# A change to a kernel

A Trainium2 kernel in Tile. Each change is traced through the code before it is run; then its result is given, and at the end why.

## The inputs

From the reference program:

~~~python
D_MODEL = 1024
BATCH = 1
SEQ = 256
DEPTH = 1
ATTN_HEADS = 6
ATTN_HEAD_DIM = 64
ATTN_WIDTH = ATTN_HEADS * ATTN_HEAD_DIM
MOBA_BLOCK = 256
MOBA_TOPK = 3
MOBA_QUERY_CHUNK = 64
SSD_HEADS = 6
SSD_HEAD_DIM = 64
SSD_WIDTH = SSD_HEADS * SSD_HEAD_DIM
SSD_GROUPS = 2
SSD_STATE = 128
SSD_CONV = 4
SSD_CHUNK = 128
XBC_WIDTH = SSD_WIDTH + 2 * SSD_GROUPS * SSD_STATE
POOL_WINDOWS = (2, 4, 8, 16)
POOL_GROUPS = len(POOL_WINDOWS)
POOL_GROUP_DIM = 64
POOL_WIDTH = POOL_GROUPS * POOL_GROUP_DIM
MIX_WIDTH = ATTN_WIDTH + SSD_WIDTH + POOL_WIDTH
IN_PROJ_WIDTH = 3 * ATTN_WIDTH + SSD_WIDTH + XBC_WIDTH + SSD_HEADS + POOL_WIDTH
FFN_HIDDEN = ((8 * D_MODEL // 3 + 255) // 256) * 256
NORM_EPS = 1e-6
NEG_INF = -1e30
CTX_LEN = 256
GRID_W = 64
N_HEADS = 8
HEAD_DIM = 64
D_ATTN = N_HEADS * 2 * HEAD_DIM
D_HYENA = D_MODEL
SHORT_CONV = 3
FILTER_EMB = 33
FILTER_ORDER = 64
DECAY_TARGET = 1e-2
FAST_DECAY_PCT = 0.3
SLOW_DECAY_PCT = 1.5
D_FF = 2816
ROPE_THETA = 10000.0
def setup_inputs(seed=0):
    out = dict(first_inputs(seed))
    for name, value in second_inputs(seed + 1).items():
        if name != "x":
            out[name + "_2"] = value
    return out
def setup_inputs(seed=0):
    import zlib
    import numpy as np
    out = dict(_drawn_inputs(seed))
    spreads = {}
    factors = {'conv_b': 3.688,
     'b_ada_2': 3.528,
     'norm_g_2': 4.758,
     'hy_conv_b_2': 8.0,
     'filt_b1_2': 6.502,
     'filt_b2_2': 5.885,
     'filt_b3_2': 4.794,
     'filt_freq_2': 8.0,
     'lambda_k1_2': 8.0,
     'subln_g_2': 8.0}
    for name, (base, spread) in spreads.items():
        noise = np.random.default_rng([zlib.crc32(name.encode()), seed]).standard_normal(out[name].shape)
        drawn = base * np.exp(spread * noise) if base else spread * noise
        out[name] = jnp.asarray(drawn.astype(out[name].dtype))
    for name, factor in factors.items():
        out[name] = (out[name] * factor).astype(out[name].dtype)
    return out
~~~

## The kernel

This version passes the check below. Parts that the changes do not touch are left out, as marked.

~~~python
import math
from contextlib import ExitStack
import numpy as np
import concourse.bass as bass
import concourse.tile as tile
import concourse.bacc as bacc
from concourse import mybir
from concourse.bass_utils import run_bass_kernel_spmd
F32 = mybir.dt.float32
F32R = mybir.dt.float32r
I32 = mybir.dt.int32
AF = mybir.ActivationFunctionType
OP = mybir.AluOpType
AX = mybir.AxisListType
T = 256
DM = 1024
HID1 = 2816
HID2 = 2816
EPS = 1e-6
NEG = -1e30
LAM_INIT = 0.8 - 0.6 * math.exp(-0.3 * 0)
CHUNK = 256
WIN_BLOCKS = ([("xbc", i) for i in range(7)] + [("z", i) for i in range(3)] + [("p", i) for i in range(2)]
              + [("q", i) for i in range(3)] + [("k", i) for i in range(3)])
WIN_START = {"q": 0, "k": 384, "v": 768, "z": 1152, "xbc": 1536, "dt": 2432, "p": 2438}
def groups_of(npairs, per):
    out = []
    i = 0
    while i < npairs:
        n = min(per, npairs - i)
        out.append((i, n))
        i += n
    return out
class Cols:
    def __init__(self):
        self.n = 0
        self.at = {}
    def add(self, name, n):
        self.at[name] = (self.n, n)
        self.n += n
PARAMS = Cols()
for _name, _n in (("norm_ffn", 8), ("norm_g", 48), ("b_ada", 72),
                  ("conv_w", 28), ("conv_b", 7), ("ssd_norm", 3), ("pool_scale", 2), ("d_skip", 3),
                  ("hy_w", 72), ("hy_b", 24), ("hy_bias", 8), ("fb1", 1), ("fb2", 1), ("fb3", 1),
                  ("ffreq", 1), ("dt_bias", 6), ("a_log", 6), ("subln", 128)):
    PARAMS.add(_name, _n)
def cols(v):
    v = np.asarray(v, dtype=np.float32).reshape(-1, 128)
    return v.T
def rows(v):
    v = np.asarray(v).reshape(1, -1)
    return np.broadcast_to(v, (128, v.shape[1]))
def pad128(v):
    out = np.zeros((128, 1), np.float32)
    out[:v.shape[0], 0] = v
    return out
def kblocks(w):
    k, n = w.shape
    return w.reshape(k // 128, 128, n).transpose(1, 0, 2)
def chunked(w, width=CHUNK):
    k, n = w.shape
    return np.ascontiguousarray(
        w.reshape(k // 128, 128, n // width, width).transpose(2, 1, 0, 3))
def wide(w):
    k, n = w.shape
    return np.ascontiguousarray(
        w.reshape(2, k // 256, 128, n // 512, 512).transpose(3, 0, 2, 1, 4))
def down_groups(w, groups):
    return np.concatenate([wide(w[p0 * 256:(p0 + n) * 256]).reshape(-1) for p0, n in groups])
CAT_ORDER = (4, 5, 6, 7, 3, 0, 1, 2)
# ... lines 71 to 130 left out
def prep(i):
# ... lines 132 to 137 left out
    p = {
        "norm_ffn": cols(g["norm_ffn"]),
        "norm_g": cols(g["norm_g_2"]), "b_ada": cols(g["b_ada_2"]),
        "conv_w": cols(g["conv_w"]), "conv_b": cols(g["conv_b"]), "ssd_norm": cols(g["ssd_norm"]),
        "pool_scale": cols(g["pool_scale"]), "d_skip": cols(np.repeat(g["d_skip"].reshape(-1), 64)),
        "hy_w": cols(g["hy_conv_w_2"]), "hy_b": cols(g["hy_conv_b_2"]), "hy_bias": cols(g["hy_bias_2"]),
        "fb1": pad128(g["filt_b1_2"][0]), "fb2": pad128(g["filt_b2_2"][0]), "fb3": pad128(np.tile(g["filt_b3_2"][0], 2)),
        "ffreq": pad128(np.tile(g["filt_freq_2"][0], 2)), "dt_bias": rows(g["dt_bias"]), "a_log": rows(g["a_log"]),
# ... lines 146 to 155 left out
    a["w_v1"] = np.ascontiguousarray(kblocks(np.concatenate([w_in[:, 1024:1152], w_in[:, 2432:2438]], axis=1)))
    pw = np.zeros((128, 2, 128), np.float32)
    for q in range(4):
        o = 64 * (q % 2)
        pw[o:o + 64, q // 2, o:o + 64] = g["pool_w"][0, q]
    a["pool_w"] = pw
    a["w_out"] = wide(g["w_out"][0].reshape(8, 128, DM)[list(CAT_ORDER)].reshape(DM, DM))
    a["w_gu"] = chunked(g["w_gate_up"][0])
# ... lines 164 to 178 left out
def body(ctx, tc, A, out, dbg=None):
    nc = tc.nc
    V, S, P, PE = nc.vector, nc.scalar, nc.gpsimd, nc.tensor
    dbg = dbg or {}
    cst = ctx.enter_context(tc.tile_pool(name="cst", bufs=1))
    wp = ctx.enter_context(tc.tile_pool(name="wp", bufs=1))
    big = ctx.enter_context(tc.tile_pool(name="big", bufs=1))
    tmp = ctx.enter_context(tc.tile_pool(name="tmp", bufs=1))
    psp = ctx.enter_context(tc.tile_pool(name="psp", bufs=1, space=bass.MemoryType.PSUM))
    NB8 = 13
    def view(t, shape):
        n = 1
        for d_ in shape[1:]:
            n *= d_
        v = t[0:shape[0], 0:n]
        if len(shape) == 3:
            v = v.rearrange("p (a b) -> p a b", a=shape[1])
        elif len(shape) == 4:
            v = v.rearrange("p (a b c) -> p a b c", a=shape[1], b=shape[2])
        elif len(shape) == 5:
            v = v.rearrange("p (a b c d) -> p a b c d", a=shape[1], b=shape[2], c=shape[3])
        return v
    def new(pool, cap, shape, dt, name, tag, bufs):
        return view(pool.tile([128, cap], dt, name=name, tag=tag, bufs=bufs), shape)
    def s8(name, shape, dt=F32):
        return new(big, 2048, shape, dt, name, "s8", NB8)
    def t2(name, shape, dt=F32):
        return new(tmp, 512, shape, dt, name, "t2", 6)
    def t1(name, shape, dt=F32):
        return new(tmp, 256, shape, dt, name, "t1", 6)
    def stat_acc(name):
        return new(tmp, 256, [128, T], F32, name, "stat", 1)
    def tiny(name, shape):
        return new(tmp, 16, shape, F32, name, "tiny", 16)
    def mm_ps(name, shape):
        return new(psp, 512, shape, F32, name, "mm", 4)
    def sm_ps(name, shape):
        return new(psp, 512, shape, F32, name, "sm", 4)
    def show(name, ap):
        if name in dbg:
            nc.sync.dma_start(dbg[name], ap)
    def f(ap):
        return ap.bitcast(F32)
    x = s8("x", [128, 2, DM])
    ident = cst.tile([128, 128], F32, name="ident")
    prm = cst.tile([128, PARAMS.n], F32, name="prm")
    gmix = cst.tile([128, 8], F32, name="gmix")
    for tb in range(2):
        for c in range(2):
            nc.sync.dma_start(x[:, tb, c * 512:c * 512 + 512], A["x"][tb, :, c * 512:c * 512 + 512])
        if tb == 0:
            nc.sync.dma_start(ident, A["ident"])
            nc.sync.dma_start(gmix, A["gmix"])
    def pc(name, j=0, n=1):
        o, _ = PARAMS.at[name]
        return prm[:, o + j:o + j + n]
    ones = cst.tile([128, 128], F32, name="ones")
    V.memset(ones, 1.0)
    def split(src, hi, lo, eng=None):
        S.copy(hi, src)
        (eng or V).tensor_tensor(lo, src, f(hi), op=OP.subtract)
    def chunk(src, kb, w, eng=None, parts=2):
        raw = new(wp, 2048, [128, kb, w], F32, "raw", "raw", 3)
# ... lines 242 to 257 left out
        def get(k, c0, c1):
            i, kk = (0, k) if k < h0 else (1, k - h0)
            return his[i][:, kk, c0:c1], los[i][:, kk, c0:c1]
        return get
    def flat(name, off, kb, w=CHUNK):
        src = A[name]
        return bass.AP(tensor=src.tensor, offset=src.offset + off, ap=[[kb * w, 128], [w, kb], [1, w]])
    def mm3(ps, wpair, xpair, first, last):
        wh, wl = wpair
        xh, xl = xpair
        PE.matmul(ps, wh, xh, start=first, stop=False)
        PE.matmul(ps, wh, xl, start=False, stop=False)
        return PE.matmul(ps, wl, xh, start=False, stop=last)
    def fm_block(ps, get, c0, hh, hl, ks):
        for n, k in enumerate(ks):
            mm = mm3(ps, get(k, c0, c0 + 128), (hh(k), hl(k)), n == 0, n == len(ks) - 1)
        return mm
    def fm_pair(items, hh, hl, ks):
        for n, k in enumerate(ks):
            for ps, get, c0 in items:
                mm3(ps, get(k, c0, c0 + 128), (hh(k), hl(k)), n == 0, n == len(ks) - 1)
    def tm_block(ps, get, w, hh, hl, tb, ks):
        t0 = tb * 128
        for n, k in enumerate(ks):
            wh, wl = get(k, 0, w)
            xh, xl = hh(k)[:, t0:t0 + 128], hl(k)[:, t0:t0 + 128]
            PE.matmul(ps, xh, wh, start=n == 0, stop=False)
            PE.matmul(ps, xh, wl, start=False, stop=False)
            PE.matmul(ps, xl, wh, start=False, stop=n == len(ks) - 1)
    def wide_part(ps, get, hh, hl, tb, k0, n, first, last):
        t0 = tb * 128
        for i in range(n):
            wh, wl = get(i, 0, 512)
            xh, xl = hh(k0 + i)[:, t0:t0 + 128], hl(k0 + i)[:, t0:t0 + 128]
            PE.matmul(ps, xh, wh, start=first and i == 0, stop=False)
            PE.matmul(ps, xh, wl, start=False, stop=False)
            PE.matmul(ps, xl, wh, start=False, stop=last and i == n - 1)
    def kb_of(t):
        return lambda k: t[:, k, :]
    def rsqrt(y, m, n):
        mh = tiny("mh", [128, n])
        q = tiny("nq", [128, n])
        V.tensor_scalar(y.bitcast(I32), m.bitcast(I32), -0.5, 1597463007.0, op0=OP.mult, op1=OP.add)
        V.tensor_scalar(mh, m, -0.5, None, op0=OP.mult)
        for _ in range(3):
            V.tensor_tensor(q, y, y, op=OP.mult)
            V.tensor_tensor(q, q, mh, op=OP.mult)
            V.scalar_tensor_tensor(y, q, 1.5, y, op0=OP.add, op1=OP.mult)
    def sumsq(dst, src, eng=None):
        n = src.shape[-1]
        jk = new(tmp, 512, [128, n], F32, "jq", "t2", 6) if n <= 512 else wada("jq", [128, n])
        if eng is V:
            V.scalar_tensor_tensor(jk, src, 1.0, src, op0=OP.mult, op1=OP.mult, accum_out=dst)
        else:
            S.activation(jk, src, AF.Square, accum_out=dst)
    def rstd(parts, scale=None):
        k = parts.shape[1]
        m = tiny("m", [128, k])
# ... lines 316 to 318 left out
        col = [slice(j, j + 1) for j in range(k)]
        if scale is None:
            for j, c in enumerate(col):
                V.tensor_scalar(m[:, c], parts[:, j, 0:1], parts[:, j, 1:2], EPS * DM, op0=OP.add, op1=OP.add)
        else:
            for j, c in enumerate(col):
                V.tensor_scalar(m[:, c], parts[:, j, 0:1], parts[:, j, 1:2], scale[:, c], op0=OP.add, op1=OP.mult)
            for j, c in enumerate(col):
                V.tensor_scalar(m[:, c], m[:, c], scale[:, c], EPS * DM, op0=OP.mult, op1=OP.add)
        V.tensor_scalar(y.bitcast(I32), m.bitcast(I32), -0.5, 1597463007.0 + 5 * 2 ** 23, op0=OP.mult, op1=OP.add)
        V.tensor_scalar(mh, m, -0.5 / DM, None, op0=OP.mult)
# ... lines 330 to 335 left out
    def by_token(src, r, share=()):
        xn = s8("xn", [128, 2, DM])
        for tb in range(2):
            for c in range(2):
                cs = slice(c * 512, c * 512 + 512)
                if tb == 1 and c in share:
                    V.tensor_scalar(xn[:, tb, cs], src[:, tb, cs], r[tb], None, op0=OP.mult)
                else:
                    S.activation(xn[:, tb, cs], src[:, tb, cs], AF.Copy, scale=r[tb])
        return xn
    def halves(r):
        return [r[:, tb:tb + 1] for tb in range(2)]
    def turn(src, p, ps=None, tbs=(0, 1)):
        if ps is None:
            ps = sm_ps("tr", [128, 2, T])
        for i in range(2):
            b = 2 * p + i
            for tb in tbs:
                PE.transpose(ps[:, i, tb * 128:tb * 128 + 128], src[:, tb, b * 128:b * 128 + 128], ident)
        return ps
    def scaled(ps, p, gcol, shift, hi, lo):
        if shift is None:
            for i in range(2):
                S.activation(hi(2 * p + i), ps[:, i], AF.Copy, scale=gcol(2 * p + i))
                V.scalar_tensor_tensor(lo(2 * p + i), ps[:, i], gcol(2 * p + i), f(hi(2 * p + i)),
                                       op0=OP.mult, op1=OP.subtract)
            return
        t = t2("nt", [128, 2, T])
        for i in range(2):
            b = 2 * p + i
            S.activation(t[:, i], ps[:, i], AF.Identity, bias=shift(b), scale=gcol(b))
            V.tensor_copy(hi(b), t[:, i])
            V.tensor_tensor(lo(b), t[:, i], f(hi(b)), op=OP.subtract)
    def to_features(src, gcol, shift, hi, lo, apart=False):
        if apart:
            ps = [turn(src, p, None, (0,)) for p in range(4)]
        for p in range(4):
            scaled(turn(src, p, ps[p], (1,)) if apart else turn(src, p), p, gcol, shift, hi, lo)
    grows = nc.dram_tensor("grows", [4, DM], F32, kind="Internal").ap()
    def row_of(dst, col, i):
        nc.sync.dma_start(bass.AP(tensor=grows.tensor, offset=grows.offset + i * DM, ap=[[1, 128], [128, 8]]), col)
        nc.sync.dma_start(dst, bass.AP(tensor=grows.tensor, offset=grows.offset + i * DM, ap=[[0, 128], [1, DM]]))
    def bcast_tok(r):
        ps = sm_ps("rb", [128, T])
        for j in range(2):
            b = t1("rbc", [128, 128])
            V.tensor_copy(b, r[:, j:j + 1].to_broadcast([128, 128]))
            PE.matmul(ps[:, j * 128:j * 128 + 128], b, ident, start=True, stop=True)
        return ps
    def pair_new(nm):
        return s8(nm + "h", [128, 8, T], F32R), s8(nm + "l", [128, 8, T], F32R)
    def wada(name, shape):
        return new(tmp, DM, shape, F32, name, "wada", 3)
    hh, hl = pair_new("hx")
    K8 = list(range(8))
    HH, HL = kb_of(hh), kb_of(hl)
# ... lines 392 to 403 left out
    mod = cst.tile([128, 72], F32, name="mod")
    modc = cst.tile([128, 40], F32, name="modc")
    def ada(j0, j1):
        for c in range(j0, j1):
            w = wada("wada", [128, DM])
            nc.sync.dma_start(w, A["w_ada"][c])
            if c < 40:
                jk = wada("jk", [128, DM])
                V.scalar_tensor_tensor(jk, w, 1.0, cc[:, 1], op0=OP.mult, op1=OP.mult, accum_out=modc[:, c:c + 1])
            V.scalar_tensor_tensor(w, w, 1.0, cc[:, 0], op0=OP.mult, op1=OP.mult, accum_out=mod[:, c:c + 1])
    kscr = nc.dram_tensor("kscr", [128, 4, DM], F32, kind="Internal").ap()
    fs = cst.tile([128, 8], F32, name="fsum")
    def hyena_filter():
# ... lines 417 to 427 left out
        MAGIC = 12582912.0
        for l in range(3):
            M_ = 128 if l == 2 else 64
            wl_ = fw[0:kk, 2:4].rearrange("p a b -> p (a b)") if l == 2 else fw[0:kk, l]
            ps = sm_ps("fm", [M_, T])
            PE.matmul(ps, wl_, cur[0:kk], start=True, stop=True)
            y = t1("fy", [M_, T])
            V.tensor_scalar(y, ps, pc(("fb1", "fb2", "fb3")[l])[0:M_], pc("ffreq")[0:M_], op0=OP.add, op1=OP.mult)
            n = t1("fn", [M_, T])
            V.tensor_scalar(n, y, 1.0 / (2 * math.pi), MAGIC, op0=OP.mult, op1=OP.add)
            V.tensor_scalar(n, n, MAGIC, None, op0=OP.subtract)
            for cst_ in (C1, C2, C3):
                V.scalar_tensor_tensor(y, n, -cst_, y, op0=OP.mult, op1=OP.add)
# ... lines 441 to 451 left out
        for hf in range(2):
# ... lines 453 to 455 left out
            for tb in range(2):
                dec = t2("dec", [128, 512])
                nc.sync.dma_start(dec, A["decay"][:, tb, cs])
                pf = sm_ps("pf", [128, 512])
                PE.matmul(pf, cur[0:64, tb * 128:tb * 128 + 128], fw4[0:64, cs], start=True, stop=True)
                pb = sm_ps("pb", [128, 512])
                PE.matmul(pb, cur[64:128, tb * 128:tb * 128 + 128], fw4[64:128, cs], start=True, stop=True)
                a = t2("fa", [128, 512])
# ... lines 464 to 467 left out
                V.tensor_tensor(fsd[:, 0, tb], a, dec, op=OP.add)
                V.tensor_tensor(fsd[:, 1, tb], a, dec, op=OP.subtract)
                S.activation(a, a, AF.Abs)
                S.activation(dec, dec, AF.Abs)
                V.tensor_tensor(a, a, dec, op=OP.add)
                fab.append(a)
                yield
            psn = sm_ps("psn", [128, 4])
            for c in range(4):
                for tb in range(2):
# ... lines 478 to 484 left out
        for hf, fsd in enumerate(fsds):
            cs = slice(hf * 512, hf * 512 + 512)
            for i in range(2):
                parts = []
                for par in (i, 1 - i):
                    ps = sm_ps("ks", [128, 512])
                    PE.matmul(ps, tf[:, 2 * par + i], fsd[:, i, par], start=True, stop=True)
                    kt = t2("kt", [128, 512])
# ... lines 493 to 495 left out
                P.tensor_tensor(ks, parts[0], parts[1], op=OP.add)
                P.tensor_tensor(parts[0], parts[0], parts[1], op=OP.subtract)
                for m, k_ in enumerate((ks, parts[0])):
                    nc.sync.dma_start(kscr[:, 2 * i + m, cs], k_)
# ... lines 500 to 511 left out
    def evac_win(ps, items):
        for j, (nm, i) in enumerate(items):
            src = ps[j]
            if nm == "xbc":
                u_ = t1("xu", [128, T])
                V.tensor_tensor(u_, src, rb0, op=OP.mult)
                src = u_
                t = t1("cv", [128, T])
                S.activation(t, src, AF.Identity, bias=pc("conv_b", i), scale=pc("conv_w", 3 * 7 + i))
                for k in range(3):
                    d = 3 - k
                    V.scalar_tensor_tensor(t[:, d:], src[:, :T - d], pc("conv_w", k * 7 + i), t[:, d:],
                                           op0=OP.mult, op1=OP.add)
                S.activation(xc[:, i], t, AF.Silu)
            elif nm == "q":
                V.scalar_tensor_tensor(qk1[:, i], src, 0.125, rb0, op0=OP.mult, op1=OP.mult)
            elif nm == "k":
                V.tensor_tensor(qk1[:, 3 + i], src, rb0, op=OP.mult)
            elif nm == "p":
                V.tensor_tensor(pl[:, i, 16:], src, rb0, op=OP.mult)
            else:
                V.tensor_tensor(z1[:, i], src, rb0, op=OP.mult)
                S.activation(z1[:, i], z1[:, i], AF.Silu)
    win_mm = {}
    def win_chunk(c):
        get = chunk(A["w_in"][c], 8, 256, (None, P if c in (1,2,3,4,5,6,7,8,) else None)) if c else get0
        if c == 0:
            ps = [mm_ps("win", [128, T]) for _ in range(2)]
            fm_pair([(ps[ob], get, ob * 128) for ob in range(2)], HH, HL, K8)
        else:
            ps = mm_ps("win", [128, 2, T])
            ps = [ps[:, ob] for ob in range(2)]
            for ob in range(2):
                mm = fm_block(ps[ob], get, ob * 128, HH, HL, K8)
            win_mm[c] = mm.ins
        evac_win(ps, WIN_BLOCKS[2 * c:2 * c + 2])
    def v_chunk(nm, w):
        getv = chunk(A[nm], 8, w, (None, P))
        ps = mm_ps("p" + nm, [128, 2, w])
        for tb in range(2):
            tm_block(ps[:, tb], getv, w, HH, HL, tb, K8)
        return ps
    def bc6(ap):
        return ap[:, None, :].to_broadcast([128, 2, 6])
    win_chunk(0)
    tri = cst.tile([128, 128], F32, name="tri")
    smask = cst.tile([128, 128], F32, name="smask")
    amask = cst.tile([128, 256], F32, name="amask")
    rope = cst.tile([128, 2, T], F32, name="rope")
    win_chunk(1)
    next(filt)
    win_chunk(2)
    ps = v_chunk("w_v1", 134)
    nc.sync.dma_start(tri, A["tri"])
    nc.sync.dma_start(smask, A["smask"])
    for tb in range(2):
        S.activation(v1[:, tb, 256:384], ps[:, tb, 0:128], AF.Copy, scale=r0[:, tb:tb + 1])
        V.scalar_tensor_tensor(dtr[:, tb], ps[:, tb, 128:134], r0[:, tb:tb + 1], pc("dt_bias", 0, 6),
                               op0=OP.mult, op1=OP.add)
    win_chunk(3)
    win_chunk(4)
    ab = tiny("ab", [128, 2, 6])
    V.scalar_tensor_tensor(ab, dtr, -1.0, dtr, op0=OP.mult, op1=OP.min)
    S.activation(ab, ab, AF.Exp)
    al = tiny("al", [128, 6])
    S.activation(al, pc("a_log", 0, 6), AF.Exp)
    den = tiny("den", [128, 2, 6])
    V.tensor_scalar(den, ab, 2.0, None, op0=OP.add)
    V.reciprocal(den, den)
    V.tensor_tensor(ab, ab, den, op=OP.mult)
    s2_ = tiny("s2", [128, 2, 6])
    V.tensor_tensor(s2_, ab, ab, op=OP.mult)
    pol = tiny("pol", [128, 2, 6])
    V.tensor_scalar(pol, s2_, 2.0 / 17, None, op0=OP.mult)
    for kk in (15, 13, 11, 9, 7, 5, 3):
        V.scalar_tensor_tensor(pol, pol, 2.0 / kk, s2_, op0=OP.add, op1=OP.mult)
    V.scalar_tensor_tensor(pol, pol, 2.0, ab, op0=OP.add, op1=OP.mult)
    dt = tiny("dt", [128, 2, 6])
    V.scalar_tensor_tensor(dt, dtr, 0.0, pol, op0=OP.max, op1=OP.add)
    dta = tiny("dta", [128, 2, 6])
    V.scalar_tensor_tensor(dta, dt, -1.0, bc6(al), op0=OP.mult, op1=OP.mult)
    ps = sm_ps("acu", [128, 2, 6])
    for c in range(2):
        with tc.issue_after(win_mm[4]):
            PE.matmul(ps[:, c], tri, dta[:, c], start=True, stop=True)
    acum = tiny("acum", [128, 2, 6])
    V.tensor_copy(acum, ps)
    ps = sm_ps("tot", [128, 6])
    PE.matmul(ps, ones, dta[:, 0], start=True, stop=True)
    dend = tiny("dend", [128, 6])
    V.tensor_tensor(dend, ps, acum[:, 0], op=OP.subtract)
    S.activation(dend, dend, AF.Exp)
    ssb = s8("ssb", [128, 2048])
    xdt = [ssb[:, 384 * i:384 * i + 384].rearrange("p (a b) -> p a b", a=6) for i in range(2)]
    xdd = ssb[:, 768:1152].rearrange("p (a b) -> p a b", a=6)
    prev = ssb[:, 1152:1536].rearrange("p (a b) -> p a b", a=6)
    GT = ssb[:, 1536:2048].rearrange("p (a b) -> p a b", a=4)
    for c in range(2):
        ps = sm_ps("xT", [128, 6, 64])
        for b in range(3):
            PE.transpose(ps[:, 2 * b:2 * b + 2].rearrange("p a c -> p (a c)"), xc[:, b, c * 128:c * 128 + 128], ident)
        V.tensor_tensor(xdt[c], ps, dt[:, c, :, None].to_broadcast([128, 6, 64]), op=OP.mult)
    V.tensor_tensor(xdd, xdt[0], dend[:, :, None].to_broadcast([128, 6, 64]), op=OP.mult)
    ps = sm_ps("bT", [128, 2, 128])
    for g in range(2):
        PE.transpose(ps[:, g], xc[:, 3 + g, 0:128], ident)
    bT = t1("bT", [128, 2, 128])
    S.copy(bT, ps)
    ps = sm_ps("stt", [128, 6, 64])
    for g in range(2):
        PE.matmul(ps[:, 3 * g:3 * g + 3].rearrange("p a c -> p (a c)"), bT[:, g],
                  xdd[:, 3 * g:3 * g + 3].rearrange("p a c -> p (a c)"), start=True, stop=True)
    S.copy(prev, ps)
    ps = sm_ps("G", [128, 4, 128])
    for g in range(2):
        for c in range(2):
            PE.matmul(ps[:, 2 * g + c], xc[:, 3 + g, c * 128:c * 128 + 128], xc[:, 5 + g, c * 128:c * 128 + 128],
                      start=True, stop=True)
    S.copy(GT, ps)
    def ssd_decay(h):
        g = h // 3
        psa = sm_ps("psa", [128, 2, 128])
        for c in range(2):
            db = t1("db", [128, 128])
            V.tensor_copy(db, dta[:, c, h:h + 1].to_broadcast([128, 128]))
            PE.matmul(psa[:, c], db, tri, start=True, stop=True)
        M = t2("M", [128, 3, 128])
        S.activation(M[:, 2], psa[:, 1], AF.Exp)
        for c in range(2):
            V.scalar_tensor_tensor(M[:, c], psa[:, c], acum[:, c, h:h + 1], smask, op0=OP.subtract, op1=OP.add)
        S.activation(M[:, 0:2], M[:, 0:2], AF.Exp)
        V.tensor_tensor(M[:, 2], M[:, 2], xc[:, 5 + g, 128:256], op=OP.mult)
        V.tensor_tensor(M[:, 0:2], M[:, 0:2], GT[:, 2 * g:2 * g + 2], op=OP.mult)
        return M
    Ms = {0: ssd_decay(0)}
    for b in range(3):
        psy = sm_ps("psy", [128, T])
        for hh_ in range(2):
            h = 2 * b + hh_
            o = 64 * hh_
            if h < 5:
                Ms[h + 1] = ssd_decay(h + 1)
            M = Ms.pop(h)
            PE.matmul(psy[o:o + 64, 0:128], xdt[0][:, h], M[:, 0], start=True, stop=True)
            PE.matmul(psy[o:o + 64, 128:256], xdt[1][:, h], M[:, 1], start=True, stop=False)
            PE.matmul(psy[o:o + 64, 128:256], prev[:, h], M[:, 2], start=False, stop=True)
        V.scalar_tensor_tensor(xc[:, b], xc[:, b], pc("d_skip", b), psy, op0=OP.mult, op1=OP.add)
    next(filt)
    win_chunk(5)
    next(filt)
    csrc = A["cc"]
    nc.sync.dma_start(cc, bass.AP(tensor=csrc.tensor, offset=csrc.offset, ap=[[0, 128], [DM, 2], [1, DM]]))
    S.activation(cc, cc, AF.Silu)
    nc.sync.dma_start(amask, A["amask"])
    nc.sync.dma_start(rope, A["rope"])
    ch, cl = pair_new("cat")
    gsel = cst.tile([128, 3, 2], F32, name="gsel")
    V.memset(gsel, 0.0)
    V.memset(gsel[:, 0, 0:1], 1.0)
    V.memset(gsel[0:64, 1, 0:1], 1.0)
    V.memset(gsel[64:128, 1, 1:2], 1.0)
    V.memset(gsel[:, 2, 1:2], 1.0)
    ys = z1
    sq = wada("ysq", [128, 3, T])
    for b in range(3):
        V.tensor_tensor(ys[:, b], xc[:, b], z1[:, b], op=OP.mult)
        S.activation(sq[:, b], ys[:, b], AF.Square)
    ps = sm_ps("gst", [128, 2, 2])
    for tb in range(2):
        for b in range(3):
            PE.matmul(ps[:, tb], sq[:, b, tb * 128:tb * 128 + 128], gsel[:, b], start=b == 0, stop=b == 2)
    m = tiny("m", [128, 2, 2])
    V.tensor_scalar(m, ps, 1.0 / 192, EPS, op0=OP.mult, op1=OP.add)
    r = tiny("r", [128, 2, 2])
    rsqrt(r.rearrange("p a b -> p (a b)"), m.rearrange("p a b -> p (a b)"), 4)
    rbs = []
    for tb in range(2):
        RB = t2("RB", [128, 2, 192])
        V.tensor_copy(RB, r[:, tb, :, None].to_broadcast([128, 2, 192]))
        rbs.append(RB.rearrange("p a b -> p (a b)"))
    for b in range(3):
        ps = sm_ps("rbg", [128, T])
        for tb in range(2):
            PE.matmul(ps[:, tb * 128:tb * 128 + 128], rbs[tb][:, b * 128:b * 128 + 128], ident, start=True, stop=True)
        t = t1("nt", [128, T])
        V.scalar_tensor_tensor(t, ys[:, b], pc("ssd_norm", b), ps, op0=OP.mult, op1=OP.mult)
        split(t, ch[:, 3 + b], cl[:, 3 + b])
    pinv = t2("pinv", [128, 2, T])
    nc.sync.dma_start(pinv, A["pinv"])
    pw = cst.tile([128, 2, 128], F32, name="pw")
    nc.sync.dma_start(pw, A["pool_w"])
    A0, A1 = plm[:, 1], plm[:, 2]
    D = slice(16, 16 + T)
    def sh(n):
        return slice(16 - n, 16 + T - n)
    P.tensor_tensor(A0[:, :, D], pl[:, :, D], pl[:, :, sh(1)], op=OP.add)
    P.tensor_tensor(A1[64:128, 0, D], A0[64:128, 0, D], A0[64:128, 0, sh(2)], op=OP.add)
    P.tensor_tensor(A1[:, 1, D], A0[:, 1, D], A0[:, 1, sh(2)], op=OP.add)
    P.tensor_copy(A1[0:64, 0, D], A0[0:64, 0, D])
    P.tensor_tensor(A0[:, 1, D], A1[:, 1, D], A1[:, 1, sh(4)], op=OP.add)
    P.tensor_tensor(A1[64:128, 1, D], A0[64:128, 1, D], A0[64:128, 1, sh(8)], op=OP.add)
    P.tensor_copy(A1[0:64, 1, D], A0[0:64, 1, D])
    P.tensor_tensor(A1[:, :, D], A1[:, :, D], pinv, op=OP.mult)
    P.tensor_tensor(A1[:, :, D], A1[:, :, D], pl[:, :, D], op=OP.subtract)
    for b in range(2):
        ps = sm_ps("pp", [128, T])
        PE.matmul(ps, pw[:, b], A1[:, b, D], start=True, stop=True)
        S.activation(ch[:, 6 + b], ps, AF.Copy, scale=pc("pool_scale", b))
        V.scalar_tensor_tensor(cl[:, 6 + b], ps, pc("pool_scale", b), f(ch[:, 6 + b]), op0=OP.mult, op1=OP.subtract)
    for c in (6, 7, 8):
        win_chunk(c)
    ps = v_chunk("w_v0", 256)
    for tb in range(2):
        S.activation(v1[:, tb, 0:256], ps[:, tb], AF.Copy, scale=r0[:, tb:tb + 1])
    def att_soft(h):
        b, o = h // 2, 64 * (h % 2)
        sc = sm_ps("sc", [128, 3, 128])
        PE.matmul(sc[:, 0], qk1[o:o + 64, b, 0:128], qk1[o:o + 64, 3 + b, 0:128], start=True, stop=True)
        PE.matmul(sc[:, 1:3].rearrange("p a c -> p (a c)"), qk1[o:o + 64, b, 128:256], qk1[o:o + 64, 3 + b, :],
                  start=True, stop=True)
        sm = t2("sm", [128, 3, 128])
        nm = tiny("nm", [128, 2])
        ssum = tiny("ssum", [128, 2])
        for i, (c0, c1) in enumerate(((1, 3), (0, 1))):
            w = sm[:, c0:c1].rearrange("p a c -> p (a c)")
            V.tensor_tensor(w, sc[:, c0:c1].rearrange("p a c -> p (a c)"), amask[:, 128 * i:256], op=OP.add)
            V.tensor_reduce(nm[:, i:i + 1], w, axis=AX.X, op=OP.max, negate=True)
            S.activation(w, w, AF.Exp, bias=nm[:, i:i + 1], accum_out=ssum[:, i:i + 1])
        V.reciprocal(ssum, ssum)
        for i, (c0, c1) in enumerate(((1, 3), (0, 1))):
            w = sm[:, c0:c1].rearrange("p a c -> p (a c)")
            if i:
                V.tensor_scalar(w, w, ssum[:, i:i + 1], None, op0=OP.mult)
            else:
                S.mul(w, w, ssum[:, i:i + 1])
        return sm
    Ps = {0: att_soft(0)}
    for b in range(3):
        po = sm_ps("po", [128, T])
        for hh_ in range(2):
            h = 2 * b + hh_
            o = 64 * hh_
            if h < 5:
                Ps[h + 1] = att_soft(h + 1)
            next(filt, None)
            sm = Ps.pop(h)
            pt = sm_ps("pt", [128, 3, 128])
            for i in range(3):
                PE.transpose(pt[:, i], sm[:, i], ident)
            PT = t2("PT", [128, 3, 128])
            S.copy(PT, pt)
            PE.matmul(po[o:o + 64, :], v1[:, 0, h * 64:h * 64 + 64], PT[:, 0:2].rearrange("p a c -> p (a c)"),
                      start=True, stop=False)
            PE.matmul(po[o:o + 64, 128:256], v1[:, 1, h * 64:h * 64 + 64], PT[:, 2], start=False, stop=True)
        split(po, ch[:, b], cl[:, b])
    show("cat_h", f(ch))
    show("cat_l", f(cl))
    CH, CL = (lambda i: ch[:, CAT_ORDER[i]]), (lambda i: cl[:, CAT_ORDER[i]])
    sq1 = tiny("sq1", [128, 2, 2])
    hh, hl = pair_new("hf")
    HFH, HFL = kb_of(hh), kb_of(hl)
    wps = {(c, tb): mm_ps("wo", [128, 512]) for c in range(2) for tb in range(2)}
    for half in range(2):
        for c in range(2):
            get = chunk(A["w_out"][c, half], 4, 512, P)
            for tb in range(2):
                wide_part(wps[c, tb], get, CH, CL, tb, 4 * half, 4, half == 0, half == 1)
                if half:
                    d = x[:, tb, c * 512:c * 512 + 512]
                    V.tensor_tensor(d, d, wps[c, tb], op=OP.add)
                    sumsq(sq1[:, tb, c:c + 1], d)
    show("x1", x)
    xn = by_token(x, halves(rstd(sq1)), (0, 1))
    for _ in range(5):
        next(filt, None)
    to_features(xn, lambda b: pc("norm_ffn", b), None, HFH, HFL)
    for _ in filt:
        pass
    show("fs", fs)
    def up_single(h_, wname, npairs, p, hid, q, eng):
        SH, SL = h_
        ga = chunk(A[wname][p], 8, 256, eng if p == 0 else None)
        ua = chunk(A[wname][npairs + p], 8, 256, eng if p == 0 else None)
        pg = mm_ps("pg", [128, 2, T])
        pu = mm_ps("pu", [128, 2, T])
        if p == 0:
            for ob in range(2):
                fm_pair([(pg[:, ob], ga, ob * 128), (pu[:, ob], ua, ob * 128)], SH, SL, K8)
        else:
            for ps, get in ((pg, ga), (pu, ua)):
                for ob in range(2):
                    fm_block(ps[:, ob], get, ob * 128, SH, SL, K8)
        a = new(tmp, 512, [128, 2, T], F32, "sg", "sg", 2)
        S.activation(a, pg, AF.Silu)
        ins = V.tensor_tensor(a, a, pu, op=OP.mult)
        split(a, hid[q // 2][:, q % 2, 0], hid[q // 2][:, q % 2, 1])
        return ins
    def up_joint(jh, jl, wname, npairs, p, hid, q):
        ga = chunk(A[wname][p], 8, 256)
        ua = chunk(A[wname][npairs + p], 8, 256)
        pg = [mm_ps("pg", [128, 512]) for _ in range(2)]
        pu = [mm_ps("pu", [128, 512]) for _ in range(2)]
        if p == 0:
            for s_ in (1, 0):
                cs = slice(s_ * T, s_ * T + T)
                SH, SL = (lambda k: jh(k)[:, cs]), (lambda k: jl(k)[:, cs])
                for ob in range(2):
                    fm_pair([(pg[ob][:, cs], ga, ob * 128), (pu[ob][:, cs], ua, ob * 128)], SH, SL, K8)
        else:
            for ps, get in ((pg, ga), (pu, ua)):
                for ob in range(2):
                    fm_block(ps[ob], get, ob * 128, jh, jl, K8)
        for ob in range(2):
            a = new(tmp, 512, [128, 512], F32, "sg", "sg", 2)
            S.activation(a, pg[ob], AF.Silu)
            ins = V.tensor_tensor(a, a, pu[ob], op=OP.mult)
            split(a, hid[q][:, 0, ob], hid[q][:, 1, ob])
        return ins
    def piece(wdn, off, n, c, half, eng=None):
        return chunk(flat(wdn, off + (2 * c + half) * n * 128 * 512, n, 512), n, 512, eng)
    def down(wdn, off, kb, streams, first, last, tail=False, eng=None, ahead={}):
        n = kb // 2
        def load(c, half, eng=None):
            return ahead.get((c, half)) or piece(wdn, off, n, c, half, eng)
        if tail:
            (h_, l_), sink = streams[0]
            ps = {(c, tb): mm_ps("pd", [128, 512]) for c in range(2) for tb in range(2)}
            for c in range(2):
                get = load(c, 0)
                for tb in range(2):
                    wide_part(ps[c, tb], get, h_, l_, tb, 0, n, True, False)
            gets = [load(c, 1) for c in range(2)]
            for tb in range(2):
                for c in range(2):
                    wide_part(ps[c, tb], gets[c], h_, l_, tb, n, n, False, True)
                    sink(ps[c, tb], c, tb, first, last)
            return
        for c in range(2):
            ps = {(i, tb): mm_ps("pd", [128, 512]) for i in range(len(streams)) for tb in range(2)}
            for half in range(2):
                get = load(c, half, eng if c == 1 else None)
                for i, ((h_, l_), sink) in enumerate(streams):
                    for tb in range(2):
                        wide_part(ps[i, tb], get, h_, l_, tb, half * n, n, half == 0, half == 1)
                        if half:
                            sink(ps[i, tb], c, tb, first, last)
    def ffn_single(h_, wup, wdn, npairs, groups, sink, each=None, hook=None, tail=False, eng=None):
        off = 0
        for gi, (p0, n) in enumerate(groups):
            hid = [s8("hid", [128, 2, 2, 2, T], F32R) for _ in range((n + 1) // 2)]
            for q in range(n):
                ins = up_single(h_, wup, npairs, p0 + q, hid, q, eng)
                if each:
                    with tc.issue_after(ins.ins):
                        each(p0 + q)
            acc = (lambda k: hid[k // 4][:, (k // 2) % 2, 0, k % 2], lambda k: hid[k // 4][:, (k // 2) % 2, 1, k % 2])
            last = gi == len(groups) - 1
            if last and hook:
                hook()
            down(wdn, off, 2 * n, [(acc, sink)], gi == 0, last, tail and last)
            off += 2 * n * 128 * DM
    ADA1 = (1, 1, 2, 1, 2, 1, 2, 1, 2, 1, 2)
    ADA2 = (5, 6, 6, 6, 6, 6, 6, 6, 6, 3, 0)
    acc_ = [0]
    def ada_next(n):
        j0, j1 = acc_[0], acc_[0] + n
        if n == 0:
            return
        ada(j0, j1)
        acc_[0] = j1
        V.tensor_tensor(mod[:, j0:j1], mod[:, j0:j1], pc("b_ada", j0, n), op=OP.add)
        if j0 < 40:
            j1 = min(j1, 40)
            V.tensor_tensor(modc[:, j0:j1], modc[:, j0:j1], pc("b_ada", j0, j1 - j0), op=OP.add)
    def a_col(nm, m_, sc_, g_):
        t = cst.tile([128, 8], F32, name=nm)
        V.scalar_tensor_tensor(t, m_[:, 8 * sc_:8 * sc_ + 8], 1.0, pc("norm_g", 8 * g_, 8), op0=OP.add, op1=OP.mult)
        return lambda b: t[:, b:b + 1]
    def sh_col(m_, k):
        return lambda b: m_[:, 8 * k + b:8 * k + b + 1]
    def g_col(nm, m_, k, g_, half):
        t = cst.tile([128, 8], F32, name=nm)
        V.scalar_tensor_tensor(t, m_[:, 8 * k:8 * k + 8], 0.5 if half else 1.0, pc("norm_g", 8 * g_, 8),
                               op0=OP.mult, op1=OP.mult)
        return t
    cx = s8("ctx", [128, 2, DM])
    for tb in range(2):
        nc.sync.dma_start(cx[:, tb], A["ctx"][tb])
    joint = []
    def jpart(i, s_):
        return lambda k: joint[2 * i + k // 4][:, k % 4, s_ * T:s_ * T + T]
    def ctx_norm():
        joint.extend(s8("j", [128, 4, 512], F32R) for _ in range(4))
        sq = tiny("sqc", [128, 2, 2])
        for tb in range(2):
            for c in range(2):
                sumsq(sq[:, tb, c:c + 1], cx[:, tb, c * 512:c * 512 + 512])
        to_features(by_token(cx, halves(rstd(sq))), a_col("Ac0", modc, 1, 0), sh_col(modc, 0), jpart(0, 1), jpart(1, 1))
    sq2, sq2g = tiny("sq2", [128, 2, 2]), tiny("sq2g", [128, 2, 2])
    fin = {}
    def sink1(ps, c, tb, first, last):
        cs = slice(c * 512, c * 512 + 512)
        d = x[:, tb, cs]
        V.tensor_tensor(d, d, ps, op=OP.add)
        if last:
            if not fin:
                fin["g"] = s8("gfin", [128, 2048])[:, 0:DM]
                src = A["gfin"]
                nc.sync.dma_start(fin["g"], bass.AP(tensor=src.tensor, offset=src.offset, ap=[[0, 128], [1, DM]]))
                fin["x"] = s8("xg", [128, 2, DM])
            g = fin["x"][:, tb, cs]
            V.tensor_tensor(g, d, fin["g"][:, cs], op=OP.mult)
            sumsq(sq2[:, tb, c:c + 1], d)
            sumsq(sq2g[:, tb, c:c + 1], g)
    ffn_single((HFH, HFL), "w_gu", "w_dn", HID1 // 256, GRP1, sink1,
               each=lambda p: ada_next(ADA1[p]), hook=ctx_norm)
    show("x2", x)
    xg = fin["x"]
    r1 = rstd(sq2)
    r12 = rstd(sq2g, r1)
    V.tensor_tensor(r12, r12, r1, op=OP.mult)
    to_features(by_token(xg, halves(r12), (0, 1)), a_col("Ax0", mod, 1, 0), sh_col(mod, 0), jpart(0, 0), jpart(1, 0))
    for tb in range(2):
        S.activation(x[:, tb], xg[:, tb], AF.Copy, scale=r1[:, tb:tb + 1])
    show("xs", x)
    def post_norm(acc, r, res, tb, to=None, sqn=None, eng=None):
        for c in range(2):
            cs = slice(c * 512, c * 512 + 512)
            d = res[:, tb, cs]
            V.scalar_tensor_tensor(d, acc[:, tb, cs], r, d, op0=OP.mult, op1=OP.add)
            if to is not None:
                nc.sync.dma_start(to[tb, :, cs], d)
            if sqn is not None:
                sumsq(sqn[:, tb, c:c + 1], d, eng)
    def next_input(acc, sq, res, acol, scol, h_, apart=False):
        sqn = tiny("sqn", [128, 2, 2])
        if apart:
            r = [rstd(sq[:, tb:tb + 1]) for tb in range(2)]
            rn = []
            for tb in range(2):
                post_norm(acc, r[tb], res, tb, None, sqn, (V, None)[tb])
                rn.append(rstd(sqn[:, tb:tb + 1]))
        else:
            r = halves(rstd(sq))
            for tb in range(2):
                post_norm(acc, r[tb], res, tb, None, sqn)
            rn = halves(rstd(sqn))
        to_features(by_token(res, rn, (0,) if apart else (0, 1)), acol, scol, kb_of(h_[0]), kb_of(h_[1]), apart)
    def into_mixer(nm, acc, sq, res, m_):
        h_ = pair_new("hm" + nm)
        next_input(acc, sq, res, a_col("A2" + nm, m_, 4, 2), sh_col(m_, 3), h_)
        return h_
# ... lines 964 to 966 left out
        def sink(ps, c, tb, first, last):
            cs = slice(c * 512, c * 512 + 512)
            d = acc[:, tb, cs]
            if first:
                S.copy(d, ps)
            else:
                V.tensor_tensor(d, d, ps, op=OP.add)
            if last:
                sumsq(sq[:, tb, c:c + 1], d)
                V.tensor_tensor(d, d, row()[:, cs], op=OP.mult)
# ... lines 977 to 1008 left out
    HH, HL, CHH, CHL = kb_of(hh), kb_of(hl), kb_of(hch), kb_of(hcl)
# ... lines 1010 to 1017 left out
    nlam = cst.tile([128, 1], F32, name="nlam")
    V.scalar_tensor_tensor(nlam, lam[:, 0:1], -1.0, lam[:, 1:2], op0=OP.mult, op1=OP.add)
    V.tensor_scalar(nlam, nlam, LAM_INIT, None, op0=OP.subtract)
    sg = cst.tile([128, 128], F32, name="sg8")
    V.tensor_scalar(sg, pc("subln", 0, 128), 1.0 - LAM_INIT, None, op0=OP.mult)
    def rotate(dst, ps, scale, eng):
        w = wada("rot", [128, 2, 2, T])
        src, sw = w[:, 0], w[:, 1]
        if scale is None:
            S.copy(src, ps)
        else:
            S.mul(src, ps, scale)
        V.stream_shuffle(sw, src, [(i + 16) % 32 for i in range(32)])
        eng.tensor_tensor(sw, sw, rope[:, None, 1, :].to_broadcast([128, 2, T]), op=OP.mult)
        eng.tensor_tensor(src, src, rope[:, None, 0, :].to_broadcast([128, 2, T]), op=OP.mult)
        eng.tensor_tensor(dst, src, sw, op=OP.add)
# ... lines 1034 to 1036 left out
        ps = mm_ps("pq", [128, 2, T])
# ... lines 1038 to 1040 left out
    LOW, HIGH = slice(0, 64), slice(64, 128)
    def proj_kv(c):
        kk = s8("kk", [128, 2, 2, 2 * T], F32R)
        get = chunk(A["w_in2"][16 + c], 8, 256)
        def stack(src, c0):
            d0, d1 = kk[:, 0, :, c0:c0 + T], kk[:, 1, :, c0:c0 + T]
            S.copy(d0[LOW], src[LOW])
            V.tensor_tensor(d0[HIGH], src[LOW], f(d0[LOW]), op=OP.subtract)
            S.copy(d1[HIGH], src[HIGH])
            V.tensor_tensor(d1[LOW], src[HIGH], f(d1[HIGH]), op=OP.subtract)
        ps = mm_ps("pk", [128, 2, T])
        for ob in range(2):
# ... lines 1053 to 1056 left out
        ps = mm_ps("pkc", [128, 2, T])
# ... lines 1058 to 1065 left out
        S.copy(qq[LOW, 1], src[HIGH])
        V.tensor_tensor(qq[LOW, 2], src[LOW], f(qq[LOW, 0]), op=OP.subtract)
        V.tensor_tensor(qq[HIGH, 2], src[HIGH], f(qq[HIGH, 1]), op=OP.subtract)
        vv = wada("vc", [128, 2, 2, 256])
        get = chunk(A["w_in2"][20 + c], 8, 256)
# ... lines 1071 to 1077 left out
    def diff_soft(kk, qq, hh_, qb):
# ... lines 1079 to 1082 left out
        for mp in range(2):
            r_ = (LOW, HIGH)[mp]
            sc = sm_ps("dsc", [128, 512])
            PE.matmul(sc, qq[:, mp, hh_, qs], kk[:, mp, hh_, :], start=True, stop=False)
            PE.matmul(sc, qq[r_, 2, hh_, qs], kk[r_, mp, hh_, :], start=False, stop=True)
# ... lines 1088 to 1097 left out
    def flush(n):
        while len(waiting) > n:
            waiting.pop(0)()
    def heads(c, kk, qq, vv):
# ... lines 1102 to 1105 left out
        def values(h, qb, PT):
            po = sm_ps("dpo", [128, 128])
            for i in range(4):
                PE.matmul(po, PT[:, i], vv[:, i // 2, i % 2, h * 128:h * 128 + 128], start=i == 0, stop=i == 3)
            S.copy(o[:, h, qb], po)
            jk = t1("jo", [128, 128])
            S.activation(jk, po, AF.Square, accum_out=ss[:, 2 * h + qb:2 * h + qb + 1])
        def finish():
            V.tensor_scalar(ss, ss, 1.0 / 128, EPS, op0=OP.mult, op1=OP.add)
            rr = tiny("rr", [128, 4])
            rsqrt(rr, ss, 4)
            ps = sm_ps("oT", [128, 2, T])
            for h, qb in todo:
                V.scalar_tensor_tensor(o[:, h, qb], o[:, h, qb], rr[:, 2 * h + qb:2 * h + qb + 1], sg,
                                       op0=OP.mult, op1=OP.mult)
                PE.transpose(ps[:, h, qb * 128:qb * 128 + 128], o[:, h, qb], ident)
            split(ps, oh[:, 2 * c:2 * c + 2], ol[:, 2 * c:2 * c + 2])
        for n, (h, qb) in enumerate(todo):
            if n + 1 < len(todo):
                soft[todo[n + 1]] = diff_soft(kk, qq, *todo[n + 1])
            p = soft.pop((h, qb))
            pt = sm_ps("dpt", [128, 4, 128])
            for i in range(4):
                PE.transpose(pt[:, i], p[:, i * 128:i * 128 + 128], ident)
            PT = new(tmp, 512, [128, 4, 128], F32, "dPT", "sg", 2)
# ... lines 1131 to 1142 left out
    def conv3(dst, src, blk):
        S.activation(dst, src, AF.Identity, bias=pc("hy_b", blk), scale=pc("hy_w", 24 + blk))
        V.scalar_tensor_tensor(dst[:, 1:], src[:, :T - 1], pc("hy_w", blk), dst[:, 1:], op0=OP.mult, op1=OP.add)
        V.scalar_tensor_tensor(dst[:, :T - 1], src[:, 1:], pc("hy_w", 48 + blk), dst[:, :T - 1],
                               op0=OP.mult, op1=OP.add)
    def hy_chunk(c):
        get = chunk(A["w_in2"][c], 8, 256)
        ps = mm_ps("pz", [128, 2, T])
        for ob in range(2):
            fm_block(ps[:, ob], get, ob * 128, HH, HL, K8)
        return ps
    for c in range(4):
        ps = hy_chunk(4 + c)
        for ob in range(2):
            conv3(u[:, 2 * c + ob], ps[:, ob], 8 + 2 * c + ob)
        ps = hy_chunk(8 + c)
# ... lines 1159 to 1169 left out
    def conv_time(qc):
        ps = sm_ps("uTp", [128, 2, 2, 128])
        for par in range(2):
            for c in range(2):
                PE.transpose(ps[:, par, c], u[:, 2 * qc + c, par::2], ident)
        uTs[qc] = t2("uT", [128, 2, 256])
        S.copy(uTs[qc].rearrange("p a (b c) -> p a b c", b=2), ps)
        for blk in (2 * qc, 2 * qc + 1):
            P.tensor_scalar(u[:, blk], u[:, blk], pc("hy_bias", blk), None, op0=OP.mult)
    def conv_freq(qc):
        uT = uTs.pop(qc)
        kq = wada("kq", [128, 4, 256])
        nc.sync.dma_start(kq, kscr[:, :, qc * 256:qc * 256 + 256])
        pa = sm_ps("pre", [128, 2, 256])
        pb = sm_ps("pim", [128, 2, 256])
        for i, par, dst in ((0, 0, pa[:, 0]), (1, 1, pa[:, 1]), (0, 1, pb[:, 0]), (1, 0, pb[:, 1])):
            PE.matmul(dst, tf[:, 2 * par + i], uT[:, par], start=True, stop=True)
        KA, KB = kq[:, 0:2], kq[:, 2:4]
# ... lines 1188 to 1190 left out
        w, sp = wsp[:, 0], wsp[:, 1]
        for m, op in enumerate((OP.add, OP.subtract)):
            V.tensor_tensor(w[:, :, m], ta, pb, op=op)
        tb_ = t2("tb", [128, 2, 256])
        tc_ = t2("tc", [128, 2, 256])
        V.tensor_tensor(ta, w[:, 0], KA, op=OP.mult)
        P.tensor_tensor(tb_, w[:, 1], KB, op=OP.mult)
        V.tensor_tensor(ta, ta, tb_, op=OP.subtract)
        P.tensor_tensor(tc_, w[:, 0], KB, op=OP.mult)
        V.tensor_tensor(tb_, w[:, 1], KA, op=OP.mult)
        V.tensor_tensor(tb_, tb_, tc_, op=OP.add)
        for i, y in enumerate((ta, tb_)):
            for m, op in ((i, OP.add), (1 - i, OP.subtract)):
                V.tensor_tensor(sp[:, m, i], y[:, 0], y[:, 1], op=op)
        sps[qc] = sp
    def conv_back(qc):
        sp = sps.pop(qc)
        for c in range(2):
            blk = 2 * qc + c
            ps = sm_ps("yfm", [128, 2, 128])
            for par in range(2):
                for i in range(2):
# ... lines 1213 to 1219 left out
    STAGES = {0: ((0, 0), ), 1: ((1, 0), ), 3: ((2, 0), (0, 1), ), 4: ((1, 1), ), 6: ((2, 1), (0, 2), ), 7: ((1, 2), ), 9: ((2, 2), (0, 3), ), 10: ((1, 3), ), 12: ((2, 3), )}
    done = [0]
    def between():
        for stage, qc in STAGES.get(done[0], ()):
            (conv_time, conv_freq, conv_back)[stage](qc)
        done[0] += 1
    for c in range(4):
        ps = hy_chunk(c)
# ... lines 1228 to 1234 left out
    def gate(nm, base):
        th = s8(nm, [128, 8, T])
        for c in range(4):
            get = chunk(A["w_in2"][base + c], 8, 256)
            ps = mm_ps("pgt", [128, 2, T])
            for ob in range(2):
                fm_block(ps[:, ob], get, ob * 128, HH, HL, K8)
            S.activation(th[:, 2 * c:2 * c + 2], ps, AF.Tanh, scale=0.5)
            between()
        return th
# ... lines 1245 to 1247 left out
        ps = mm_ps("pda", [128, 2, T])
# ... lines 1249 to 1251 left out
        V.scalar_tensor_tensor(d, d, 1.0, ps, op0=OP.add, op1=OP.mult)
# ... lines 1253 to 1261 left out
    for c in range(4):
        get = chunk(A["w_hy"][c], 8, 256)
        ps = mm_ps("phy", [128, 2, T])
# ... lines 1265 to 1267 left out
        V.scalar_tensor_tensor(d, d, 1.0, ps, op0=OP.add, op1=OP.mult)
        V.tensor_tensor(d, d, th[0][:, 2 * c:2 * c + 2], op=OP.add)
        S.mul(mh_[:, 2 * c:2 * c + 2], d, 0.5)
        V.scalar_tensor_tensor(ml_[:, 2 * c:2 * c + 2], d, 0.5, f(mh_[:, 2 * c:2 * c + 2]),
                               op0=OP.mult, op1=OP.subtract)
    MH, ML = kb_of(mh_), kb_of(ml_)
    yo = s8("yo", [128, 2, DM])
# ... lines 1275 to 1292 left out
def kernel(**inputs):
    arrays = prep(inputs)
    nc = bacc.Bacc("TRN2", target_bir_lowering=False, num_devices=1)
    A = {}
    feed = {}
    for k, v in arrays.items():
        nm = "in_" + k + "_dram"
        A[k] = nc.dram_tensor(nm, v.shape, F32, kind="ExternalInput").ap()
        feed[nm] = v
    out = nc.dram_tensor("out_0_dram", (2, 128, DM), F32, kind="ExternalOutput").ap()
# ... lines 1303 to 1307 left out
~~~

## The check

Each version is built for the chip and then run in the instruction-level simulator with its race detector on. The run must end, and the outputs must be finite and agree with the reference within bounds. A version can fail by a data race, a semaphore race, a deadlock, NaN or inf, wrong values, a read of memory that it has not written, or a refusal by the build. The simulator fills memory that was never written with NaN and refuses most reads of bytes that still belong to an earlier tile. Tile gives a tile its slot at its first write; tiles of one tag take their slots in the order in which the code first writes them, while other ready work may be reordered; a deadlock over slots is found when the kernel is built. The race detector takes semaphore waits and drains, with what follows from them, as order. Queue order serves between TensorE's matmuls and transposes, except in the row-tile case below; on another engine it does not order a compute instruction's write after an earlier compute instruction's read, whatever the distance. It also counts as data races, when nothing orders them, two engines on one PSUM bank and 32-partition quadrant, reads included; two matmuls from different row tiles of one tiling mode into one bank and quadrant; and two Pool instructions in which different Q7 cores both read or both write the same 16 partitions, the cores being counted from each operand's start partition. A wait on an engine's compute instruction covers its earlier compute instructions. Most reads of SBUF or PSUM bytes last written under another tensor's name are refused, padding included.

## Change 1, to the kernel above

~~~diff
--- before.py
+++ after.py
@@ -713,11 +713,6 @@
     P.tensor_copy(A1[0:64, 1, D], A0[0:64, 1, D])
     P.tensor_tensor(A1[:, :, D], A1[:, :, D], pinv, op=OP.mult)
     P.tensor_tensor(A1[:, :, D], A1[:, :, D], pl[:, :, D], op=OP.subtract)
-    for b in range(2):
-        ps = sm_ps("pp", [128, T])
-        PE.matmul(ps, pw[:, b], A1[:, b, D], start=True, stop=True)
-        S.activation(ch[:, 6 + b], ps, AF.Copy, scale=pc("pool_scale", b))
-        V.scalar_tensor_tensor(cl[:, 6 + b], ps, pc("pool_scale", b), f(ch[:, 6 + b]), op0=OP.mult, op1=OP.subtract)
     for c in (6, 7, 8):
         win_chunk(c)
     ps = v_chunk("w_v0", 256)
@@ -754,6 +749,12 @@
             if h < 5:
                 Ps[h + 1] = att_soft(h + 1)
             next(filt, None)
+            if h == 1:
+                for b in range(2):
+                    ps = sm_ps("pp", [128, T])
+                    PE.matmul(ps, pw[:, b], A1[:, b, D], start=True, stop=True)
+                    S.activation(ch[:, 6 + b], ps, AF.Copy, scale=pc("pool_scale", b))
+                    V.scalar_tensor_tensor(cl[:, 6 + b], ps, pc("pool_scale", b), f(ch[:, 6 + b]), op0=OP.mult, op1=OP.subtract)
             sm = Ps.pop(h)
             pt = sm_ps("pt", [128, 3, 128])
             for i in range(3):
~~~

### Trace

1. The diff has two hunks.
   - Hunk 1 deletes the pool projection block ahead of `for c in (6, 7, 8): win_chunk(c)`. The block holds two "pp" tiles (tag "sm", one PSUM bank each), two matmuls on `pw` and `A1`, and the writes of `ch[:, 6:8]` and `cl[:, 6:8]`.
   - Hunk 2 puts the same block into the attention loop under `if h == 1:`, after `next(filt, None)` and before `sm = Ps.pop(h)`. It binds the Python names `b` and `ps`.

2. Hunk 1: does anything between the old place and the new one read `ch[:, 6]`, `ch[:, 7]` or their `cl` partners? `win_chunk` uses `HH, HL`, and `v_chunk` the same. The first printed reader of `ch` is `wide_part(... CH, CL ...)` in the w_out loop, after all heads. Closed. Between the places the printed lines write neither `A1` nor `pl`, so the matmul's operand is unchanged. The waits of the deleted block move along with its instructions, since Tile derives them from the operands.

3. Hunk 2, slots of tag "sm" (4 buffers): can the new tiles starve the loop? First-write order for outer `b` = 0 is: sc of head 0; sc of head 1; pt of head 0; po at head 0's first value matmul; sc of head 2; any tiles of the filter; pp0; pp1; pt of head 1. Only `po` stays live across these. Each pp is released by its ScalarE and VectorE reads, neither of which depends on a later "sm" tile. No cycle shows. Part of the filter generator `hyena_filter` is left out, and `plm`'s allocation is left out too.

4. Engine legality of the moved lines: the matmul writes 256 fp32 columns (1 KiB) of a 2 KiB bank. ScalarE and VectorE read PSUM and write SBUF; VectorE has one PSUM tensor, and `ch` is its other tensor input. Both are permitted by the Trainium skill's PSUM page. Operands and shapes are as they were.

5. Python scope: which names used after the block are overwritten by it? `ps` is not read again inside the attention loop. `h` and `o` were computed earlier, and the block does not touch them, so `Ps.pop(1)`, `v1[:, 0, 64:128]` and `po[64:128, :]` stay right. `b`, however, is the loop variable of `for b in range(3)`, and the block runs `for b in range(2)` in the same function scope.

6. Trips by hand.
   - Outer `b` = 0, `hh_` = 0: h = 0, the block is skipped and `po[0:64]` is filled.
   - Outer `b` = 0, `hh_` = 1: h = 2*0+1 = 1, the block runs with b = 0, then 1, and leaves b = 1. `po[64:128]` is filled. After the inner loop comes `split(po, ch[:, b], cl[:, b])` with b = 1, so heads 0 and 1 land in `ch[:, 1]` and `cl[:, 1]`.
   - Outer `b` = 1 is reassigned by its iterator: h = 2, 3. Its `split` writes `ch[:, 1]` again, overwriting the first pair.
   - Outer `b` = 2: h = 4, 5, `split` writes `ch[:, 2]`.

7. Who now writes `ch[:, 0]`? The printed writers are `ch[:, 3 + b]` for b = 0..2 (blocks 3, 4, 5), `ch[:, 6 + b]` (6, 7) and the attention `split` (1, 1, 2). Block 0 of `ch` and of `cl` has no writer: 256 fp32 columns, 1024 bytes per partition in each tile. `pair_new` only allocates; it does not fill.

8. Who reads it? `CH = lambda i: ch[:, CAT_ORDER[i]]` with `CAT_ORDER = (4, 5, 6, 7, 3, 0, 1, 2)`. Half 0 reads indices 0..3, blocks 4, 5, 6, 7, all written. Half 1, `wide_part(wps[c, tb], get, CH, CL, tb, 4, 4, ...)`, i = 0 reads block 3, and i = 1 reads `CH(5)` = `ch[:, 0]`. At c = 0, tb = 0 the matmul's stationary operand is `ch[:, 0, 0:128]`, which this tile never wrote. The "s8" slot either holds an earlier tile's bytes, so the read is refused, or bytes never written.

9. The repeated write of `ch[:, 1]` is not a race: Tile orders the two by its write dependence. It would give wrong values, but nothing uses those before step 8's read.

10. Weighing: the unwritten block follows from Python name binding alone, so it holds on every schedule, and the read comes at the first half-1 group of w_out, before any output. The forecast is a refused read of `ch[:, 0]`; wrong values or NaN would only come later.

Verdict before the run: it reads memory that it has not written, or goes out of bounds (chance of passing: 2 in 100).

### Result

The version read memory that it had not written, or went out of bounds.

~~~text
RuntimeError: Attempt to read data for sbuf tensor cath_881 (id: 127) accessed memory that's uninitialized
~~~

## Trying a fix

Steps 5 to 8 found this fault. The `cath` in `cath_881` is the name `pair_new("cat")` gives `ch`, whose block 0 nobody writes once the moved loop leaves `b` at 1 before `split`. A repair has to keep the outer `b`; renaming the moved loop's variable does so where the clash arises.

~~~diff
--- before.py
+++ after.py
@@ -751,9 +751,9 @@
             next(filt, None)
             if h == 1:
-                for b in range(2):
+                for pb_ in range(2):
                     ps = sm_ps("pp", [128, T])
-                    PE.matmul(ps, pw[:, b], A1[:, b, D], start=True, stop=True)
-                    S.activation(ch[:, 6 + b], ps, AF.Copy, scale=pc("pool_scale", b))
-                    V.scalar_tensor_tensor(cl[:, 6 + b], ps, pc("pool_scale", b), f(ch[:, 6 + b]), op0=OP.mult, op1=OP.subtract)
+                    PE.matmul(ps, pw[:, pb_], A1[:, pb_, D], start=True, stop=True)
+                    S.activation(ch[:, 6 + pb_], ps, AF.Copy, scale=pc("pool_scale", pb_))
+                    V.scalar_tensor_tensor(cl[:, 6 + pb_], ps, pc("pool_scale", pb_), f(ch[:, 6 + pb_]), op0=OP.mult, op1=OP.subtract)
             sm = Ps.pop(h)
             pt = sm_ps("pt", [128, 3, 128])
~~~

With `pb_` as the inner name, `b` stays 0 at the first `split`, so blocks 0, 1 and 2 of `ch` and `cl` are each written once and 6 and 7 by the moved block. No tile is added. The remaining risk is one the first fault hid, a fault that shows only after the refused read; `A1` and `pw` live longer, but a deadlock over slots is found when the kernel is built, and change 1 was built. Step 3 shows no cycle in tag "sm", so a pass is likely. Chance of passing: 86 in 100.

The patched version passed the check.

The run confirms that renaming the inner variable to `pb_` cures the fault in the simulator; the patched version was not run on a chip. The patch adds no order, and the block keeps its new place under `if h == 1:`, so nothing of the change is given up. No fault that the refused read had hidden appeared.

## Why change 1 failed

The deciding rule is that of Python's names, and it comes from the code: a `for` inside another `for` of the same function rebinds a shared loop variable, and the outer loop restores it only at its next pass. Before the change the block stood ahead of the attention loop's `for b in range(3)`, which rebinds the name and so protected `split`.

A chip would be harmed too (not run): block 0 would hold leftover bytes, and the results of heads 0 and 1 would be lost.

The trace in hindsight. The forecast was right, and by the real cause. Step 6 decided it by running the loop variable by hand; steps 7 and 8 carried it to the unwritten block and its reader, and their counts (1024 bytes per partition, blocks 4 to 7 in half 0, index 5 giving block 0) hold.

Step 2 is false in "The first printed reader of `ch` is `wide_part`": `split` reads `f(hi)`, so `ch[:, 3 + b]` and `ch[:, b]` are read earlier. For blocks 6 and 7 the conclusion stands.

Step 3 lists the filter's tiles only after sc of head 2, though `next(filt, None)` also runs at head 0, before pt of head 0. It left those tiles open because `hyena_filter` is partly left out; the patched version, with the block still at head 1, was built and ran, which settles that no slot deadlock arises there.

Step 9 is false in "It would give wrong values": the second write leaves heads 2 and 3 in `ch[:, 1]`, where they belong, so the only fault is the missing block 0 of `ch` and `cl`. It is also false that nothing uses the first write's values before step 8's read, since `split` reads them back through `f(hi)`. The repeated write is absent from the patched version.

To carry over. When a block with its own loop is moved inside another loop of the same function, compare the loop names and run the outer name's value through every later use in that pass; a name that happens to end at the right value passes by coincidence.
